# A change to a kernel

A Trainium2 kernel in raw Bass. Each change is traced through the code before it is run; then its result is given, and at the end why.

## The inputs

From the reference program:

~~~python
D_MODEL = 2048
BATCH = 1
SEQ = 256
DEPTH = 2
MLSTM_WIDTH = D_MODEL
MLSTM_HEADS = 4
MLSTM_HEAD_DIM = MLSTM_WIDTH // MLSTM_HEADS
CHUNK = 128
QK_CONV = 5
FGATE_BIAS_LO = 3.0
FGATE_BIAS_HI = 6.0
CONV_WIDTH = D_MODEL
CONV_KERNEL = 31
EPS = 1e-6
_SIZES = (MLSTM_WIDTH,) * 5 + (4 * MLSTM_HEADS,) + (CONV_WIDTH,) * 3 + (D_MODEL,) * 2
N_IN = int(sum(_SIZES))
_OFFSETS = tuple(int(o) for o in np.cumsum(_SIZES)[:-1])
GATE_OFFSET = 5 * MLSTM_WIDTH
kernel_name = "bidir_mlstm_conformer_conv_gated_hybrid"
_drawn_inputs = setup_inputs
def setup_inputs(seed: int = 0) -> dict:
    key = jax.random.key(seed)
    ks = jax.random.split(key, 16)
    f32 = jnp.float32
    L, D, H = DEPTH, D_MODEL, MLSTM_HEADS
    nrm = lambda k, shape, scale: scale * jax.random.normal(k, shape, f32)
    x = nrm(ks[0], (BATCH, SEQ, D), 1.0)
    norm_w = 1.0 + nrm(ks[1], (L, D), 0.02)
    w_in = nrm(ks[2], (L, D, N_IN), D ** -0.5)
    b_in = nrm(ks[3], (L, N_IN), 0.02)
    f_bias = jnp.linspace(FGATE_BIAS_LO, FGATE_BIAS_HI, H, dtype=f32)
    b_in = b_in.at[:, GATE_OFFSET + H:GATE_OFFSET + 2 * H].add(f_bias)
    b_in = b_in.at[:, GATE_OFFSET + 3 * H:GATE_OFFSET + 4 * H].add(f_bias)
    qk_conv_w = nrm(ks[4], (L, QK_CONV, 2 * MLSTM_WIDTH), QK_CONV ** -0.5)
    mlstm_norm_w = 1.0 + nrm(ks[5], (L, MLSTM_WIDTH), 0.02)
    w_a = nrm(ks[6], (L, MLSTM_WIDTH, D), MLSTM_WIDTH ** -0.5)
    dw_w = nrm(ks[7], (L, CONV_KERNEL, CONV_WIDTH), CONV_KERNEL ** -0.5)
    dw_b = nrm(ks[8], (L, CONV_WIDTH), 0.02)
    ln_w = 1.0 + nrm(ks[9], (L, CONV_WIDTH), 0.02)
    ln_b = nrm(ks[10], (L, CONV_WIDTH), 0.02)
    w_b = nrm(ks[11], (L, CONV_WIDTH, D), CONV_WIDTH ** -0.5)
    w_out = nrm(ks[12], (L, D, D), D ** -0.5)
    final_norm_w = 1.0 + nrm(ks[13], (D,), 0.02)
    return {"x": x, "norm_w": norm_w, "w_in": w_in, "b_in": b_in,
            "qk_conv_w": qk_conv_w, "mlstm_norm_w": mlstm_norm_w, "w_a": w_a,
            "dw_w": dw_w, "dw_b": dw_b, "ln_w": ln_w, "ln_b": ln_b, "w_b": w_b,
            "w_out": w_out, "final_norm_w": final_norm_w}
def setup_inputs(seed=0):
    import zlib
    import numpy as np
    out = dict(_drawn_inputs(seed))
    spreads = {}
    factors = {'norm_w': 3.038,
     'mlstm_norm_w': 6.278,
     'dw_b': 5.337,
     'ln_w': 8.0,
     'ln_b': 8.0,
     'final_norm_w': 2.778}
    for name, (base, spread) in spreads.items():
        noise = np.random.default_rng([zlib.crc32(name.encode()), seed]).standard_normal(out[name].shape)
        drawn = base * np.exp(spread * noise) if base else spread * noise
        out[name] = __import__('jax').numpy.asarray(drawn.astype(out[name].dtype))
    for name, factor in factors.items():
        out[name] = (out[name] * factor).astype(out[name].dtype)
    return out
~~~

## The kernel

This version passes the check below. Parts that the changes do not touch are left out, as marked.

~~~python
from contextlib import ExitStack
import concourse.bass as bass
from concourse import mybir
F32 = mybir.dt.float32
F32R = mybir.dt.float32r
ALU = mybir.AluOpType
ACT = mybir.ActivationFunctionType
ds = bass.ds
P = 128
L = 2
D = 2048
S = 256
ST = S // P
KT = D // P
H = 4
HT = KT // H
DH = D // H
# ... lines 18 to 21 left out
SKEW = 112
EPS = 1e-6
NG = 4 * H
# ... lines 25 to 30 stand in the diff
N_GLU, N_HEAD, N_GA, N_ZB, N_GB, N_OUT = KT, 10 * H, KT, KT // 2, KT, KT // 2
AT_GLU = 0
AT_HEAD = AT_GLU + N_GLU
# ... lines 34 to 37 left out
NP = AT_OUT + N_OUT
# ... lines 39 to 41 left out
DW_W = QK_W + QK_TAPS * 2 * KT
MNORM_W, DW_B, LN_W, LN_B = (DW_W + (DW_TAPS + i) * KT for i in range(4))
PARS = LN_B + KT
# ... lines 45 to 51 stand in the diff
        self.eng, self.sem, self.base, self.k, self.outer = eng, sem, 0, 0, []
    def mark(self, instruction):
        instruction.then_inc(self.sem, 1)
        self.k += 1
    def wait(self, back=0):
        self.eng.wait_ge(self.sem, self.base + (self.k - back))
# ... lines 58 to 64 left out
def build_trunk(nc, x, norm_w, w_in, b_in, qk_conv_w, mlstm_norm_w, w_a, dw_w, dw_b,
                ln_w, ln_b, w_b, w_out, final_norm_w, out):
    with ExitStack() as ctx:
        def sb(name, shape, dt=F32):
            return ctx.enter_context(nc.sbuf_tensor(name, shape, dt))
        def sem(name):
            return ctx.enter_context(nc.semaphore(name))
        X = sb("X", [P, KT, S])
        Hs = sb("Hs", [P, KT, 2 * S], F32R)
        YC = sb("YC", [P, KT, 2 * S], F32R)
        sb("SKEW", [P, SKEW])
        RAW = sb("RAW", [P, QC, KQ, PC])
        W = sb("W", [P, QC, 2, KQ, PC], F32R)
        CP = sb("CP", [P, KT * CW + PAD])
        M = sb("M", [P, KT, S])
        HEAD = sb("HEAD", [P, KT, S])
        QB = sb("QB", [P, HT, S])
        EW = sb("EW", [P, HT, S])
        QPAD = sb("QPAD", [P, 2, S + QK_TAPS - 1])
        T = sb("T", [P, 2, 2, S])
        ROWS = sb("ROWS", [2 * H, 2, S])
        ACC = sb("ACC", [P, 2, S])
        CWT = sb("CWT", [P, 2, DW_TAPS + 1])
        RR = sb("RR", [P, S])
        PAR = sb("PAR", [P, L * PARS + KT])
        IDENT = sb("IDENT", [P, P])
        ONES = sb("ONES", [P, P])
        GBIAS = sb("GBIAS", [2 * NG, L])
        SEL = sb("SEL", [2 * NG, NG])
        GC = sb("GC", [P, ST, 4, 2 * H])
        CCOL = sb("CCOL", [P, ST, 2 * H])
# ... lines 96 to 101 stand in the diff
        K_, V_, SO_ = (HEAD[:, HT * i:HT * (i + 1), :] for i in (0, 2, 3))
        VS = V_.rearrange("p (s a) b -> p s (a b)", s=ST)
        VB = HEAD[:, HT:HT + 2, :].rearrange("p a b -> p (a b)")
        KV_ = K_
# ... lines 106 to 112 stand in the diff
        ps = ctx.enter_context(nc.psum_tensor("ps", [P, 4, 2 * S], F32))
        px = ctx.enter_context(nc.psum_tensor("px", [P, 4, 2 * S], F32))
        x_rows_in = [sem(f"x_rows_in{i}") for i in range(2)]
# ... lines 116 to 131 left out
        squared = sem("squared")
        sq_added = sem("sq_added")
# ... lines 134 to 140 left out
        gates_mm, gates_low = sem("gates_mm"), sem("gates_low")
        gates_made, gates_turned = sem("gates_made"), sem("gates_turned")
        gcols_made, grows_mm = sem("gcols_made"), sem("grows_mm")
        f_abs, f_exp, f_log = sem("f_abs"), sem("f_exp"), sem("f_log")
# ... lines 145 to 151 stand in the diff
        pw_made, pw_summed = sem("pw_made"), sem("pw_summed")
        dens, dens_inv, dens_spread = sem("dens"), sem("dens_inv"), sem("dens_spread")
        a_made = sem("a_made")
# ... lines 155 to 170 left out
        y_turned = sem("y_turned")
        y_rows = [sem(f"y_rows{s}") for s in range(ST)]
        stored = sem("stored")
# ... lines 174 to 179 left out
        def param_rows(row, src):
            n, done = src.shape[1], 0
            while done < n:
                at = row + done
                k = min(n - done, P - at % P)
                row_loads.append((PROWS[at % P:at % P + k, ds(at // P, L, PBLK), :],
# ... lines 186 to 209 left out
        def _(sp):
            norm_rows, norm_src = row_loads[0]
            sp.dma_start(norm_rows, norm_src).then_inc(nw_in, 16)
            def load_x(i):
                cols = slice(i * D // 2, (i + 1) * D // 2)
                sp.dma_start(XROWS[:, :, cols], x.rearrange("b (s p) d -> p (b s) d", p=P)[:, :, cols]
                             ).then_inc(x_rows_in[i], 16)
            def load_quarter(w, l, col, n, c):
                sp.wait_ge(lo_made, n * QC + (c + 1))
# ... lines 219 to 228 left out
            for dst, src in row_loads[1:]:
                sp.dma_start(dst, src).then_inc(rows_in, 16)
            sp.wait_ge(gbias_clear, 1)
            sp.dma_start(GBIAS[0:NG, :], b_in[:, GATE0:GATE0 + NG].rearrange("l g -> g l"),
                         allow_slow_non_contiguous=True).then_inc(bias_in, 16)
            for l in range(L):
                if l > 0:
                    load_pair(w_in_v, l, GLU_A, l * NP)
                if l == 0:
                    sp.wait_ge(x_turned, 8)
                    sp.wait_ge(x_summed, 2 * ST)
                else:
                    sp.wait_ge(m_lo, l * 4)
                sp.dma_start(GW, w_in_v[l, :, :, GATE0:GATE0 + NG]).then_inc(gate_in, 16)
# ... lines 243 to 247 left out
                for h in range(0, H):
                    n = l * NP + AT_HEAD + h * 10
                    sp.wait_ge(v_made, l * H + h + 1)
                    sp.dma_start(VB, b_in[l:l + 1, h * DH + V_T * P:h * DH + V_T * P + DH].partition_broadcast(P)
                                 ).then_inc(v_bias_in, 16)
                    for i, first in enumerate((K_T, Q_T, V_T, O_T, Z_T)):
# ... lines 254 to 261 left out
                for j in range(0, N_GB // 2):
                    n = l * NP + AT_GB + j * 2
                    load_pair(w_in_v, l, j * PC + G_B, n)
# ... lines 265 to 277 stand in the diff
            steps.mark(nc.gpsimd.memset(IDENT[:], 0.0))
            steps.wait()
            nc.gpsimd.affine_select(out=IDENT[:], in_=IDENT[:], compare_op=ALU.not_equal, fill=1.0,
# ... lines 281 to 286 left out
            for d in (5, 7):
                pool.wait_ge(x_copied, d + 1)
                for t in range(2):
                    i = nc.gpsimd.tensor_scalar(HEAD[:, 2 * d + t, :], X[:, 2 * d + t, :],
                                                NW[:, 2 * d + t:2 * d + t + 1], None, ALU.mult)
                i.then_inc(xw_late, 1)
            pool.wait_ge(rows_turned, 1)
            steps.mark(nc.gpsimd.memset(CP[:, 0:KT * CW].rearrange("p (t c) -> p t c", c=CW)
                                        [:, :, 0:PAD], 0.0))
# ... lines 296 to 302 stand in the diff
                    pool.sem_inc(heads_seen, 1)
                    for d in range(2):
                        sign = 1 - 2 * d
                        w = EW[:, 2 * d:2 * d + 2, :]
# ... lines 307 to 311 left out
                    nc.gpsimd.tensor_tensor(out=VS, in0=VS,
                                            in1=VB.unsqueeze(1).to_broadcast([P, ST, DH]),
                                            op=ALU.add).then_inc(v_made, 1)
        @block.scalar
        def _(act):
# ... lines 317 to 320 left out
            def low_half(n, k, bias=None):
# ... lines 322 to 324 left out
                if bias is None:
                    nc.scalar.copy(T[:, q, :, :], ps[:, 2 * q:2 * q + 2, S:2 * S]
                                   ).then_inc(low_out, 1)
                    return
                for t in range(2):
                    i = nc.scalar.activation(T[:, q, t, :], ps[:, 2 * q + t, S:2 * S], ACT.Identity,
                                             bias=bias(t))
                i.then_inc(low_out, 1)
            def split_rest(n, k, first=1, last=QC):
                for c in range(first, last):
# ... lines 335 to 338 left out
            def square_duo(l, d):
                act.wait_ge(sq_added, l * (N_OUT - 1) + (d + 1))
                q = d % 2
                nc.scalar.activation(EW[:, 2 * q:2 * q + 2, :], X[:, 2 * d:2 * d + 2, :], ACT.Square
                                     ).then_inc(squared, 1)
            def weigh_duo(l, d, column):
                for t in range(2):
                    i = nc.scalar.activation(HEAD[:, 2 * d + t, :], X[:, 2 * d + t, :], ACT.Identity,
                                             scale=PAR[:, column + t:column + t + 1])
# ... lines 348 to 355 left out
            def square_rows(i):
# ... lines 357 to 359 left out
                cols = slice(i * D // 2, (i + 1) * D // 2)
                for s in range(ST):
                    at = i * ST + s
                    nc.scalar.activation(SQUARES[s], XROWS[:, s, cols], ACT.Square,
                                         accum_out=R4[:, at:at + 1]).then_inc(x_summed, 1)
            act.sem_inc(cb_lo, 1)
            act.sem_inc(v_made, 1)
            def root_rows():
                act.wait_ge(x_total, 1)
                root(R4[:, 0:ST], R4[:, 0:ST], rms_made)
# ... lines 370 to 387 left out
            for l in range(L):
# ... lines 389 to 393 left out
                def glu_bias(j, half):
                    return lambda t: par(l, j * 2 + (B_CONV + KT * half + t))
# ... lines 396 to 399 left out
                for g in range(3):
                    split_hi(n0 + 1, g + 1)
# ... lines 402 to 407 stand in the diff
                norm_high(3)
                if l == 0:
                    act.wait_ge(rows_turned, 1)
                    nc.scalar.copy(PAR[:], px[:].rearrange("p a b -> p (a b)")[:, 0:L * PARS + KT]
# ... lines 412 to 421 left out
                act.wait_ge(gates_mm, l + 1)
# ... lines 423 to 430 left out
                nc.scalar.activation(A_R, A_R, ACT.Exp, scale=-1.0).then_inc(f_exp, 1)
# ... lines 432 to 437 left out
                nc.scalar.activation(ROWS[:, 1, :], ROWS[:, 1, :], ACT.Exp)
# ... lines 439 to 445 left out
                with act.Fori(0, H) as h:
# ... lines 447 to 472 left out
                    nc.scalar.activation(EW[:], KV_, ACT.Square).then_inc(ht_sq, 1)
# ... lines 474 to 477 left out
                    nc.scalar.activation(R4[:, 0:ST], px[:, 0:ST, 0], ACT.Sqrt, bias=EPSC[:],
                                         scale=1.0 / DH).then_inc(ht_rms, 1)
# ... lines 480 to 489 left out
                    nc.scalar.copy(YC[:, ds(h * HT, HT), 0:S], KV_).then_inc(ya_hi, 1)
# ... lines 491 to 576 left out
                for d in range(N_OUT):
                    n = l * NP + AT_OUT
                    if d < N_OUT - 1 or l < L - 1:
                        split_rest(n, d, 0)
                    else:
                        nc.scalar.activation(R4[:, 2:3], EPSC[:], ACT.Sqrt)
                        act.wait_ge(sq_added, l * (N_OUT - 1) + (d + 1))
                        for t in range(2):
                            act.wait_ge(tile_out, t + 1)
                            nc.scalar.activation(EW[:, 2 + t, :], X[:, 2 * d + t, :], ACT.Square
                                                 ).then_inc(squared, 1)
                            nc.scalar.activation(HEAD[:, 2 * d + t, :], X[:, 2 * d + t, :], ACT.Identity,
                                                 scale=PAR[:, L * PARS + 2 * d + t:L * PARS + 2 * d + t + 1]
# ... lines 590 to 594 left out
                    if l < L - 1:
                        weighed_high(l + 1, d, xw_made, l * N_OUT + (d + 1))
                if l < L - 1:
                    nc.scalar.activation(R4[:, 2:3], EPSC[:], ACT.Sqrt)
            act.wait_ge(summed, L)
# ... lines 600 to 609 stand in the diff
            v = nc.vector
            def split_lo(n, c):
                dve.wait_ge(hi_made, n * QC + (c + 1))
                v.tensor_tensor(WL[:, c, :, :], RAW[:, c, :, :], WH[:, c, :, :].bitcast(F32),
                                ALU.subtract).then_inc(lo_made, 1)
            def pair_out(n, k, dst):
                dve.wait_ge(low_out, n + (k + 1))
                q = k % 2
                v.tensor_tensor(dst, ps[:, 2 * q:2 * q + 2, 0:S], T[:, q, :, :], ALU.add
# ... lines 619 to 623 left out
            v.memset(ONES[:], 1.0).then_inc(ones_made, 1)
            dve.sem_inc(lo_made, QC)
            dve.sem_inc(sq_added, 2)
            dve.sem_inc(m_sum, 1)
            dve.wait_ge(ident_made, 1)
            v.tensor_tensor(SEL[:], IDENT[0:2 * NG, 0:NG], IDENT[0:2 * NG, NG:2 * NG], ALU.add
# ... lines 630 to 632 left out
            steps.wait()
            dve.sem_inc(nw_made, 1)
            def weighed_low(at, d):
                dve.wait_ge(xw_hi, at * N_OUT + (d + 1))
                v.tensor_tensor(YC[:, 2 * d:2 * d + 2, S:2 * S], HEAD[:, 2 * d:2 * d + 2, :],
                                YC[:, 2 * d:2 * d + 2, 0:S].bitcast(F32), ALU.subtract
                                ).then_inc(xw_lo, 1)
            def copy_duo(d):
                dve.wait_ge(x_turned, d + 1)
                bank = ps[:, d, :] if d < 4 else px[:, d - 4, :]
                v.tensor_copy(X[:, 2 * d:2 * d + 2, :], bank.rearrange("p (b c) -> p b c", c=S)
                              ).then_inc(x_copied, 1)
            def weigh(d):
                dve.wait_ge(x_copied, d + 1)
                for t in range(2):
                    i = v.tensor_scalar(HEAD[:, 2 * d + t, :], X[:, 2 * d + t, :],
                                        NW[:, 2 * d + t:2 * d + t + 1], None, ALU.mult)
# ... lines 650 to 654 left out
            dve.sem_inc(pairs_out, 1)
# ... lines 656 to 661 left out
            dve.sem_inc(pairs_out, 1)
# ... lines 663 to 676 left out
            v.tensor_tensor(R4[:, 0:ST], R4[:, 0:ST], R4[:, ST:2 * ST], ALU.add).then_inc(x_total, 1)
            weighed_low(0, 6)
            split_lo(0, 3)
# ... lines 680 to 685 stand in the diff
                v.tensor_tensor(ACC[:], ACC[:], EW[:, 2 * q:2 * q + 2, :], ALU.add
                                ).then_inc(sq_added, 1)
            for l in range(L):
                n0 = l * NP
                def norm_group(g):
                    h = HEAD[:, 4 * g:4 * g + 4, :]
                    v.tensor_tensor(h, h, spread(RR[:], 4), ALU.mult).then_inc(h_made, 1)
                def norm_low(g):
                    dve.wait_ge(h_hi, l * 4 + (g + 1))
                    v.tensor_tensor(Hs[:, 4 * g:4 * g + 4, S:2 * S], HEAD[:, 4 * g:4 * g + 4, :],
                                    Hs[:, 4 * g:4 * g + 4, 0:S].bitcast(F32), ALU.subtract
                                    ).then_inc(h_lo, 1)
                def scaled_out(k, dst):
                    dve.wait_ge(low_out, n0 + (k + 1))
                    v.tensor_tensor(dst, ps[:, 2 * k:2 * k + 2, 0:S], T[:, k, :, :], ALU.add
                                    ).then_inc(pairs_out, 1)
                    dve.wait_ge(pairs_out, n0 + (k + 3))
                    i = v.tensor_tensor(dst, dst, spread(RR[:], 2), ALU.mult)
# ... lines 704 to 708 left out
                def conv_begin(tile):
                    steps.wait()
# ... lines 711 to 715 left out
                def conv_taps(tile, first, last):
                    for i in range(first, last):
                        k = taps[i]
                        for t in range(2):
                            steps.wait(1)
# ... lines 721 to 742 left out
                steps.wait()
# ... lines 744 to 768 left out
                steps.wait()
                steps.mark(v.tensor_tensor(GATES, GATES, RR[0:2 * NG, :], ALU.mult))
                steps.wait()
# ... lines 772 to 777 left out
                steps.wait()
# ... lines 779 to 789 left out
                steps.wait()
# ... lines 791 to 795 left out
                steps.wait()
                dve.wait_ge(f_log, l + 1)
                steps.mark(v.tensor_tensor(F_R, F_R, A_R, ALU.subtract))
                steps.wait()
                steps.mark(v.tensor_tensor_scan(G_R, F_R, Z_R, 0.0, ALU.add, ALU.add))
                steps.wait()
                steps.mark(v.tensor_tensor(C_R, I_R, G_R, ALU.subtract))
                steps.wait()
                steps.mark(v.tensor_tensor_scan(ROWS[:, 0, :], C_R, C_R, 0.0, ALU.max, ALU.max))
                steps.mark(v.tensor_copy(CB_R, C_R[:, ::-1]))
                steps.wait(1)
                steps.mark(v.scalar_tensor_tensor(out=N_R, in0=G_R, scalar=-1.0, in1=ROWS[:, 0, :],
                                                  op0=ALU.mult, op1=ALU.subtract))
                steps.wait()
                steps.mark(v.tensor_scalar(N_R, N_R, EXP_CAP, None, ALU.min))
                steps.wait()
                v.tensor_copy(ROWS[:, 1, :], N_R[:, ::-1]).then_inc(m_made, 1)
# ... lines 813 to 816 left out
                with dve.Fori(0, 2) as i:
# ... lines 818 to 821 left out
                    for j in range(3):
                        for k, dst, first, last in ((2 * j, QB[:, 0:2, :], 10 * j, 10 * j + 5),
# ... lines 824 to 830 left out
                            conv_taps(duo, first + 4, last)
# ... lines 832 to 839 left out
                steps.mark(v.tensor_copy(CCOL[:, :, H:2 * H], cc[:, :, 3 * H:4 * H]))
                ec = px[:, 3, 4 * ST * H:8 * ST * H].rearrange("p (s c) -> p s c", s=ST)
                for d in range(2):
# ... lines 843 to 855 stand in the diff
                    u = dve.snap(l * H + h)
                    duo = dve.snap(h * 2 + 4)
                    def with_taps(k, a, b, first=0):
# ... lines 859 to 863 left out
                    def narrow_conv(i, dst, first):
                        dve.wait_ge(pairs_out, n + (i + 3))
                        for tap in range(QK_TAPS):
                            for t in range(2):
                                src = QPAD[:, t, tap:tap + S]
                                w = par(l, h * HT + (QK_W + tap * 2 * KT + first + t))
                                if tap == 0:
                                    steps.mark(v.tensor_scalar(dst[:, t, :], src, w, None, ALU.mult))
                                    continue
                                steps.wait(1)
                                ins = v.scalar_tensor_tensor(out=dst[:, t, :], in0=src, scalar=w,
                                                             in1=dst[:, t, :], op0=ALU.mult,
                                                             op1=ALU.add)
# ... lines 877 to 883 left out
                    dve.wait_ge(m_spread, u + 1)
                    for d in range(2):
                        for st in range(ST):
                            i = v.tensor_scalar(EW[:, 2 * d + st, :], px[:, 1, d * S:(d + 1) * S],
                                                CCOL[:, st, ds(h + d * H, 1)], 0.0,
                                                ALU.subtract, ALU.max)
# ... lines 890 to 932 left out
                    steps.wait()
                    steps.mark(v.tensor_tensor(R4, R4, px[:, 1, 0:2 * ST], ALU.max))
                    steps.wait()
                    v.reciprocal(R4, R4).then_inc(dens_inv, 1)
# ... lines 937 to 944 left out
                    for d in range(2):
                        q = QB[:, 2 * d:2 * d + 2, :]
                        steps.mark(v.tensor_tensor(q, q, spread(px[:, 0, d * S:(d + 1) * S], 2),
                                                   ALU.mult))
                    steps.wait()
                    v.tensor_tensor(QB[:, 0:2, :], QB[:, 0:2, :], QB[:, 2:4, :], ALU.add
# ... lines 951 to 956 left out
                    v.tensor_tensor(KV_, px[:, 2:4, :].rearrange("p a (b c) -> p (a b) c", c=S), SO_,
                                    ALU.mult).then_inc(ht_made, 1)
# ... lines 959 to 961 left out
                    steps.mark(v.tensor_tensor(EW[:, 0:2, :], EW[:, 0:2, :], EW[:, 2:4, :], ALU.add))
                    steps.wait()
                    v.tensor_tensor(EW[:, 0, :], EW[:, 0, :], EW[:, 1, :], ALU.add
                                    ).then_inc(ht_added, 1)
                    split_lo(n + 9, 2)
                    conv_taps(duo, 26, 29)
                    split_lo(n + 9, 3)
# ... lines 969 to 975 stand in the diff
                    dve.wait_ge(ht_spread, u + 1)
                    steps.mark(v.tensor_tensor(KV_, KV_, spread(px[:, 0, S:2 * S], HT), ALU.mult))
# ... lines 978 to 980 left out
                    steps.wait()
                    for t in range(HT):
                        if t % 2 == 0:
                            dve.wait_ge(z_silu, u * 2 + (t // 2 + 1))
                        i = v.scalar_tensor_tensor(out=KV_[:, t, :], in0=KV_[:, t, :],
                                                   scalar=par(l, h * HT + (MNORM_W + t)),
                                                   in1=QB[:, t, :], op0=ALU.mult, op1=ALU.mult)
# ... lines 988 to 990 left out
                    v.tensor_tensor(YC[:, ds(h * HT, HT), S:2 * S], KV_,
                                    YC[:, ds(h * HT, HT), 0:S].bitcast(F32), ALU.subtract
# ... lines 993 to 1029 left out
                for g in range(1, 4):
                    steps.wait()
                    steps.mark(v.tensor_tensor(EW[:], conv_out(0, 4) if g == 1 else EW[:],
                                               conv_out(4 * g, 4), ALU.add))
                steps.wait()
# ... lines 1035 to 1042 left out
                steps.wait()
                for g in range(4):
                    v.tensor_tensor(conv_out(4 * g, 4), conv_out(4 * g, 4), spread(RR[:], 4),
                                    ALU.subtract).then_inc(centred, 1)
                    if g < 2:
                        split_lo(n + 2, g + 1)
                def add_c(g):
# ... lines 1050 to 1052 left out
                    v.tensor_tensor(EW[:], EW[:], QB[:], ALU.add).then_inc(c_added, 1)
# ... lines 1054 to 1069 left out
                steps.wait()
# ... lines 1071 to 1092 left out
                def add_b(tile, unit, n, k):
# ... lines 1094 to 1097 left out
                    steps.wait()
                    m = M[:, ds(tile, 2), :]
                    v.tensor_tensor(m, m, QB[:, 2:4, :], ALU.add).then_inc(m_sum, 1)
# ... lines 1101 to 1114 left out
                def merged_low(g):
                    dve.wait_ge(m_hi, l * 4 + (g + 1))
                    v.tensor_tensor(Hs[:, 4 * g:4 * g + 4, S:2 * S], M[:, 4 * g:4 * g + 4, :],
                                    Hs[:, 4 * g:4 * g + 4, 0:S].bitcast(F32), ALU.subtract
# ... lines 1119 to 1128 left out
                steps.mark(v.memset(ACC[:], 0.0))
                merged_low(3)
                steps.wait()
                split_lo(n, 3)
                def add_x(tile, n, k):
                    xt, q = X[:, ds(tile, 2), :], k % 2
                    dve.wait_ge(multiplied, n * QC + (k + 2) * QC)
                    v.tensor_tensor(xt, xt, ps[:, 2 * q:2 * q + 2, S:2 * S], ALU.add
                                    ).then_inc(low_out, 1)
                    dve.wait_ge(low_out, n + (k + 1))
                    v.tensor_tensor(xt, xt, ps[:, 2 * q:2 * q + 2, 0:S], ALU.add
                                    ).then_inc(pairs_out, 1)
                for d in range(N_OUT):
                    last = d == N_OUT - 1 and l == L - 1
                    if not last:
                        split_lo(n + (d + 1), 0)
                    if d > 0 and l < L - 1:
                        weighed_low(l + 1, d - 1)
                    if not last:
# ... lines 1148 to 1155 stand in the diff
                            v.tensor_tensor(xt, xt, ps[:, 2 + t, 0:S], ALU.add).then_inc(tile_out, 1)
                        continue
                    add_x(2 * d, n, d)
                    if d < N_OUT - 1:
                        add_squares(l, d, d % 2)
                if l < L - 1:
                    weighed_low(l + 1, N_OUT - 1)
            dve.wait_ge(rms_made, L + 1)
# ... lines 1164 to 1173 stand in the diff
            def multiply(n, k, act_in, made=None, base=0, size=KQ, late=None, at=QC - 1):
                q = k % 2
                for c in range(QC):
                    if c == at and late is not None:
# ... lines 1178 to 1181 left out
                    for kk in range(KQ):
# ... lines 1183 to 1185 left out
                        for t in range(2):
                            mm(ps[:, 2 * q + t, :], WH[:, c, kk, t * P:t * P + P], act_in[:, kt, :],
                               start=(kt == 0), stop=False)
                        for t in range(2):
                            i = mm(ps[:, 2 * q + t, S:2 * S], WL[:, c, kk, t * P:t * P + P],
                                   act_in[:, kt, 0:S], start=False, stop=(kt == KT - 1))
                    i.then_inc(multiplied, 1)
            def multiply_turned(n, k):
                q = k % 2
                for c in range(QC):
# ... lines 1196 to 1198 left out
                    for kk in range(KQ):
                        kt = c * KQ + kk
                        for s in range(ST):
                            bank = ps[:, 2 * q + s, :].rearrange("p (a b) -> p a b", a=2)
                            mm(bank, Hs[:, kt, s * P:(s + 1) * P], W[:, c, :, kk, :],
                               start=(kt == 0), stop=False)
                            i = mm(bank[:, 1, :], Hs[:, kt, S + s * P:S + (s + 1) * P],
                                   W[:, c, 0, kk, :], start=False, stop=(kt == KT - 1))
                    i.then_inc(multiplied, 1)
            pe.sem_inc(multiplied, QC)
# ... lines 1209 to 1212 left out
            for half, bank in enumerate((ps, px)):
                pe.wait_ge(x_rows_in[half], 16)
                if half == 1:
                    pe.wait_ge(nw_made, 1)
                for t in range(KT // 2):
                    for s in range(ST):
                        at = (t % 2) * S + s * P
# ... lines 1220 to 1224 left out
            def turn_params():
                pe.wait_ge(rows_in, 16 * (len(row_loads) - 1))
                pe.wait_ge(h_made, 1)
                for b in range(L * PBLK + 1):
                    rows = P if b < L * PBLK else KT
# ... lines 1230 to 1237 left out
            def column_sums(bank, tiles, first=True, last=True):
                for s in range(ST):
                    for t, tile in enumerate(tiles):
                        i = mm(bank[:, s, 0:1], tile[:, s * P:(s + 1) * P], ONES[:, 0:1],
                               start=(first and t == 0), stop=(last and t == len(tiles) - 1))
                return i
# ... lines 1244 to 1249 left out
            for l in range(L):
# ... lines 1251 to 1255 left out
                def sum_squares():
                    pe.wait_ge(sq_added, (l - 1) * (N_OUT - 1) + (N_OUT + 1))
                    pe.wait_ge(squared, l * N_OUT)
                    sum_channels(0, [ACC[:, t, :] for t in range(2)] + [EW[:, t, :] for t in range(2, 4)],
                                 summed)
                if l == 0:
                    multiply(n0, 0, YC, xw_lo, 0, 2, late=first_scale)
                    multiply(n0, 1, YC, late=turn_params, at=2)
                    pe.wait_ge(par_made, 1)
                else:
                    multiply(n0, 0, YC, xw_lo, l * N_OUT, 2, late=sum_squares, at=2)
# ... lines 1267 to 1269 left out
                for k in range(KT):
                    i = mm(px[0:2 * NG, 0, :], GS[:, k, :, :].rearrange("p a g -> p (a g)"), YC[:, k, :],
                           start=(k == 0), stop=(k == KT - 1))
                i.then_inc(gates_mm, 1)
                def turn_gates():
                    pe.wait_ge(sel_made, 1)
                    pe.wait_ge(gates_made, l + 1)
                    for s in range(ST):
                        i = mm(px[:, s, 0:NG], GATES[:, s * P:(s + 1) * P], SEL[:],
# ... lines 1279 to 1282 left out
                for kind in range(2):
                    for s in range(ST):
                        dst = px[0:2 * H, 2, kind * S + s * P:kind * S + (s + 1) * P]
                        mm(dst, GC[:, s, 2 * kind, :], IDENT[:], start=True, stop=False)
                        i = mm(dst, GC[:, ST - 1 - s, 2 * kind + 1, :], IDENT[:, ::-1],
                               start=False, stop=True)
                i.then_inc(grows_mm, 1)
                multiply(n0, 3, Hs)
                with pe.Fori(2, N_GLU // 2) as j:
# ... lines 1292 to 1297 stand in the diff
                        at = (b // 2) * 4 * ST * H + s * 4 * H + (b % 2) * 2 * H
                        i = mm(px[:, 3, at:at + 2 * H], rows[:, s * P:(s + 1) * P],
                               IDENT[0:2 * H, 0:2 * H], start=True, stop=True)
                i.then_inc(ccol_mm, 1)
                with pe.Fori(0, H) as h:
                    n = pe.snap(l * NP + AT_HEAD + h * 10)
                    u = pe.snap(l * H + h)
                    def spread_rms():
# ... lines 1306 to 1316 stand in the diff
                    pe.wait_ge(qk_silu, u * 4 + 4)
                    for s in range(ST):
                        for k in range(HT):
                            i = mm(px[:, 0, s * S:(s + 1) * S], K_[:, k, s * P:(s + 1) * P],
# ... lines 1321 to 1324 left out
                    for d in range(2):
                        for lt in range(ST):
                            i = mm(px[:, 1, d * ST + lt:d * ST + lt + 1],
                                   EW[:, d, lt * P:(lt + 1) * P], ONES[:, 0:1],
# ... lines 1329 to 1332 left out
                    spread_columns(0, 0, R4, dens_spread)
# ... lines 1334 to 1336 left out
                    for k in range(HT):
                        for s in range(ST):
                            i = mm(px[:, 2 + k // 2, (k % 2) * S:(k % 2 + 1) * S],
# ... lines 1340 to 1344 left out
                    column_sums(px, [EW[:, 0, :]]).then_inc(ht_summed, 1)
# ... lines 1346 to 1353 left out
                sum_channels(0, [EW[:, t, :] for t in range(2)], mean_mm)
# ... lines 1355 to 1357 left out
                sum_channels(1, [EW[:, t, :] for t in range(2)], c_summed)
# ... lines 1359 to 1367 left out
                with pe.Fori(0, N_OUT // 2 - l // (L - 1)) as j:
# ... lines 1369 to 1371 left out
            def multiply_by_tile(n, act_in):
                for t in range(2):
                    for c in range(QC):
# ... lines 1375 to 1377 left out
                        for kk in range(KQ):
                            kt = c * KQ + kk
                            mm(ps[:, 2 + t, :], WH[:, c, kk, t * P:t * P + P], act_in[:, kt, :],
                               start=(kt == 0), stop=False)
                            i = mm(ps[:, 2 + t, S:2 * S], WL[:, c, kk, t * P:t * P + P],
                                   act_in[:, kt, 0:S], start=False, stop=(kt == KT - 1))
                    i.then_inc(tile_done, 1)
            multiply(L * NP - 2, 0, Hs)
            multiply_by_tile(L * NP - 1, Hs)
            def turn_y(bank, s, first, last):
                for t in range(first, last):
# ... lines 1389 to 1405 stand in the diff
        "ln_w", "ln_b", "w_b", "w_out", "final_norm_w"]
_OUT = ((1, S, D), "float32")
def kernel(**inputs):
# ... lines 1409 to 1424 left out
~~~

## The check

Each version is built for the chip and then run in the instruction-level simulator with its race detector on. The run must end, and the outputs must be finite and agree with the reference within bounds. A version can fail by a data race, a semaphore race, a deadlock, NaN or inf, wrong values, a read of memory that it has not written, or a refusal by the build. The simulator fills memory that was never written with NaN and refuses most reads of bytes that still belong to an earlier tile.

## Change 1, to the kernel above

~~~diff
--- before.py
+++ after.py
@@ -25,6 +25,8 @@
 GATE0 = 5 * D
 GLU_A, GLU_B, Z_B, G_A, G_B = (GATE0 + NG + i * D for i in range(5))
 EXP_CAP = 88.0
+LOW_AT = 32
+MROWS = LOW_AT + 2 * H
 QC = 4
 KQ = KT // QC
 PC = 2 * P
@@ -45,7 +47,8 @@
 PBLK = PARS // P
 assert PBLK * P == PARS
 Q_T, K_T, V_T, O_T, Z_T = (i * KT for i in range(5))
-Y_SPLIT = 10
+Y_PARTS = ((slice(0, D // 4), slice(D // 4, D // 2), slice(D // 2, D)),
+           (slice(D // 2, 3 * D // 4), slice(3 * D // 4, D), slice(0, D // 2)))
 HEAD_STEPS = 108
 class Steps:
     def __init__(self, eng, sem):
@@ -96,6 +99,8 @@
         ECOL = sb("ECOL", [P, 2, H, ST])
         R4 = sb("R4", [P, 2 * ST])[:]
         EPSC = sb("EPSC", [P, 1])
+        HSEL = sb("HSEL", [MROWS, H], F32R)
+        MASK = sb("MASK", [2 * H, 2])
         NW = sb("NW", [P, KT])
         GS = sb("GS", [P, KT, 2, NG], F32R)
         WH, WL = W[:, :, 0, :, :], W[:, :, 1, :, :]
@@ -106,7 +111,7 @@
         GW = M[:, 2 * HT, :].rearrange("p (k g) -> p k g", k=KT)
         GLOW, GATES = M[0:2 * NG, 2 * HT + 1, :], M[0:2 * NG, 2 * HT + 2, :]
         F_R, A_R, I_R, G_R, C_R, CB_R, Z_R, N_R = (M[0:2 * H, i, :] for i in range(8))
-        RS = EW[0:2 * H, 0:2, :]
+        MR = GS[0:MROWS, :, :, :].rearrange("p k a g -> p (k a g)")
         XROWS = M[:, :, :].rearrange("p (s a) b -> p s (a b)", s=ST)
         SQUARES = tuple(b[:].rearrange("p a b -> p (a b)") for b in (EW, QB))
         PROWS = CP[:, 0:(L * PBLK + 1) * P].rearrange("p (b c) -> p b c", c=P)
@@ -145,7 +150,8 @@
         m_made, rows_made, ccol_mm = sem("m_made"), sem("rows_made"), sem("ccol_mm")
         glu_sig = sem("glu_sig")
         qk_summed, qk_silu = sem("qk_summed"), sem("qk_silu")
-        rs_made = sem("rs_made")
+        mask_made, hsel_made, mr_clear, mr_made = (sem("mask_made"), sem("hsel_made"),
+                                                   sem("mr_clear"), sem("mr_made"))
         scores, m_spread, e_spread = sem("scores"), sem("m_spread"), sem("e_spread")
         e_ready, exp_made, masked = sem("e_ready"), sem("exp_made"), sem("masked")
         heads_seen = sem("heads_seen")
@@ -265,13 +271,12 @@
                     load_pair(w_b_v, l, j * PC, n + 1)
                 for j in range(0, N_OUT):
                     load_pair(w_out_v, l, j * PC, l * NP + AT_OUT + j)
-            for i in range(2):
+            for i in range(3):
                 for s in range(ST):
                     sp.wait_ge(y_rows[s], i + 1)
-                    half = i if s == 0 else 1 - i
-                    cols = slice(half * D // 2, (half + 1) * D // 2)
+                    cols = Y_PARTS[s][i]
                     sp.dma_start(out_v[:, s, cols], XROWS[:, s, cols]).then_inc(stored, 16)
-            sp.wait_ge(stored, 2 * 16 * ST)
+            sp.wait_ge(stored, 3 * 16 * ST)
         @block.gpsimd
         def _(pool):
             steps = Steps(pool, pool_steps)
@@ -296,7 +301,15 @@
             steps.mark(nc.gpsimd.memset(CP[:, KT * CW:], 0.0))
             steps.wait()
             pool.sem_inc(pads_made, 1)
+            for d in range(2):
+                steps.mark(nc.gpsimd.memset(MASK[:, d:d + 1], float(d)))
+                steps.wait()
+                steps.mark(nc.gpsimd.memset(MASK[0:H, d:d + 1], float(1 - d)))
+            steps.wait()
+            pool.sem_inc(mask_made, 1)
             for l in range(L):
+                pool.wait_ge(gates_mm, l + 1)
+                nc.gpsimd.memset(MR.bitcast(F32), 0.0).then_inc(mr_clear, 1)
                 with pool.Fori(0, H) as h:
                     u = pool.snap(l * H + h)
                     pool.wait_ge(exp_made, u + 1)
@@ -402,6 +415,8 @@
                     norm_high(g)
                     if g == 0:
                         act.wait_ge(gate_in, l * 16 + 16)
+                        if l > 0:
+                            act.wait_ge(m_spread, l * H)
                         nc.scalar.copy(GS[:, :, 0, :], GW).then_inc(gw_hi, 1)
                 low_half(n0, 0)
                 split_hi(n0 + 2, 0)
@@ -600,10 +615,10 @@
             root(ps[:, 0:ST, 0], R4[:, 0:ST], rms_made)
             act.wait_ge(inv_made, 2)
             for i in range(2):
-                act.wait_ge(y_turned, i + 3)
-                cols = slice((1 - i) * D // 2, (2 - i) * D // 2)
-                nc.scalar.activation(XROWS[:, 1, cols], ps[:].rearrange("p a b -> p (a b)")[:, cols],
-                                     ACT.Identity, scale=R4[:, 1:2]).then_inc(y_rows[1], 1)
+                act.wait_ge(y_turned, 2 * i + 2)
+                for cols in Y_PARTS[1][2 * i:2 * i + 2 - i]:
+                    nc.scalar.activation(XROWS[:, 1, cols], ps[:].rearrange("p a b -> p (a b)")[:, cols],
+                                         ACT.Identity, scale=R4[:, 1:2]).then_inc(y_rows[1], 1)
         @block.vector
         def _(dve):
             steps = Steps(dve, dve_steps)
@@ -680,6 +695,13 @@
             weighed_low(0, 7)
             dve.wait_ge(rms_made, 1)
             v.reciprocal(R4[:, 0:ST], R4[:, 0:ST]).then_inc(inv_made, 1)
+            steps.mark(v.tensor_tensor(HSEL[:], IDENT[0:MROWS, 0:H], IDENT[0:MROWS, H:2 * H], ALU.add))
+            for at in (LOW_AT, LOW_AT + H):
+                steps.wait()
+                steps.mark(v.tensor_tensor(HSEL[:], HSEL[:].bitcast(F32), IDENT[0:MROWS, at:at + H],
+                                           ALU.add))
+            steps.wait()
+            dve.sem_inc(hsel_made, 1)
             def add_squares(l, d, q):
                 dve.wait_ge(squared, l * N_OUT + (d + 1))
                 dve.wait_ge(sq_added, l * (N_OUT - 1) + (d + 2))
@@ -843,13 +865,18 @@
                     steps.mark(v.tensor_copy(
                         ECOL[:, d, :, :].rearrange("p h s -> p s h"),
                         ec[:, :, 3 * d * H:(3 * d + 1) * H]))
-                def one_head_rows(h):
-                    v.tensor_scalar(RS[:, 0, :], ROWS[:, 0, :], IDENT[0:2 * H, ds(h, 1)],
-                                    None, ALU.mult)
-                    v.tensor_scalar(RS[:, 1, :], ROWS[:, 0, ::-1],
-                                    IDENT[0:2 * H, ds(h + H, 1)], None, ALU.mult
-                                    ).then_inc(rs_made, 1)
-                one_head_rows(0)
+                dve.wait_ge(mr_clear, l + 1)
+                dve.wait_ge(mask_made, 1)
+                for d, rows in enumerate((ROWS[:, 0, :], ROWS[:, 0, ::-1])):
+                    steps.mark(v.tensor_scalar(MR[0:2 * H, d * S:(d + 1) * S], rows, MASK[:, d:d + 1],
+                                               None, ALU.mult))
+                steps.wait()
+                for d, rows in enumerate((ROWS[:, 0, :], ROWS[:, 0, ::-1])):
+                    i = v.scalar_tensor_tensor(out=MR[LOW_AT:MROWS, d * S:(d + 1) * S], in0=rows,
+                                               scalar=MASK[:, d:d + 1],
+                                               in1=MR[0:2 * H, d * S:(d + 1) * S].bitcast(F32),
+                                               op0=ALU.mult, op1=ALU.subtract)
+                i.then_inc(mr_made, 1)
                 with dve.Fori(0, H) as h:
                     steps.enter(h, HEAD_STEPS)
                     n = dve.snap(l * NP + AT_HEAD + h * 10)
@@ -969,7 +996,6 @@
                     pair_out(n, 8, QB[:, 0:2, :])
                     dve.wait_ge(ht_rms, u + 1)
                     v.reciprocal(R4[:, 0:ST], R4[:, 0:ST]).then_inc(ht_inv, 1)
-                    one_head_rows(h + 1)
                     split_lo(n + 10, 0)
                     conv_taps(duo, 29, DW_TAPS)
                     split_lo(n + 10, 1)
@@ -1148,8 +1174,16 @@
                         for c in range(1, QC):
                             split_lo(n + (d + 1), c)
                     if last:
+                        dve.wait_ge(sq_added, l * (N_OUT - 1) + (N_OUT + 1))
+                        v.tensor_tensor(ACC[:, 0, :], ACC[:, 0, :], ACC[:, 1, :], ALU.add
+                                        ).then_inc(sq_added, 1)
                         for t in range(2):
                             xt = X[:, 2 * d + t, :]
+                            if t == 1:
+                                dve.wait_ge(sq_added, l * (N_OUT - 1) + (N_OUT + 2))
+                                dve.wait_ge(squared, L * N_OUT)
+                                v.tensor_tensor(ACC[:, 0, :], ACC[:, 0, :], EW[:, 2, :], ALU.add
+                                                ).then_inc(sq_added, 1)
                             dve.wait_ge(tile_done, t + 1)
                             v.tensor_tensor(xt, xt, ps[:, 2 + t, S:2 * S], ALU.add).then_inc(tile_low, 1)
                             dve.wait_ge(tile_low, t + 1)
@@ -1164,10 +1198,10 @@
             v.reciprocal(R4[:, 0:ST], R4[:, 0:ST]).then_inc(inv_made, 1)
             dve.wait_ge(inv_made, 2)
             for i in range(2):
-                dve.wait_ge(y_turned, i + 1)
-                cols = slice(i * D // 2, (i + 1) * D // 2)
-                v.tensor_scalar(XROWS[:, 0, cols], px[:].rearrange("p a b -> p (a b)")[:, cols],
-                                R4[:, 0:1], None, ALU.mult).then_inc(y_rows[0], 1)
+                dve.wait_ge(y_turned, 2 * i + 1)
+                for cols in Y_PARTS[0][2 * i:2 * i + 2 - i]:
+                    v.tensor_scalar(XROWS[:, 0, cols], px[:].rearrange("p a b -> p (a b)")[:, cols],
+                                    R4[:, 0:1], None, ALU.mult).then_inc(y_rows[0], 1)
         @block.tensor
         def _(pe):
             mm = nc.tensor.matmul
@@ -1292,6 +1326,7 @@
                     n = pe.snap(l * NP + j * 2)
                     multiply(n, 0, Hs)
                     multiply(n, 1, Hs)
+                pe.wait_ge(hsel_made, 1)
                 pe.wait_ge(rows_made, l + 1)
                 for s in range(ST):
                     for b, rows in enumerate((C_R, CB_R, N_R, ROWS[:, 1, :])):
@@ -1306,11 +1341,9 @@
                         pe.wait_ge(ht_inv, u + 1)
                         spread_columns(0, S, R4[:, 0:ST], ht_spread)
                     multiply(n, 0, Hs)
-                    pe.wait_ge(rs_made, u + (l + 1))
-                    for d in range(2):
-                        i = mm(px[:, 1, d * S:(d + 1) * S], ONES[0:2 * H, :], RS[:, d, :],
-                               start=True, stop=True)
-                    i.then_inc(m_spread, 1)
+                    pe.wait_ge(mr_made, l + 1)
+                    mm(px[:, 1, :], HSEL[:, ds(h, 1)].to_broadcast([MROWS, P]), MR,
+                       start=True, stop=True).then_inc(m_spread, 1)
                     for k in range(1, 4):
                         multiply(n, k, Hs)
                     multiply_turned(n, 4)
@@ -1389,17 +1422,15 @@
                     i = nc.tensor.transpose(bank[:, t // 4, (t % 4) * P:(t % 4 + 1) * P],
                                             HEAD[:, t, s * P:(s + 1) * P], IDENT[:])
                 return i
+            pe.wait_ge(sq_added, (L - 1) * (N_OUT - 1) + (N_OUT + 3))
+            column_sums(ps, [ACC[:, 0, :]], last=False)
             pe.wait_ge(xw_made, L * N_OUT - 1)
             turn_y(px, 0, 0, KT // 2).then_inc(y_turned, 1)
-            turn_y(px, 0, KT // 2, KT - 2)
-            pe.wait_ge(sq_added, (L - 1) * (N_OUT - 1) + (N_OUT + 1))
-            pe.wait_ge(squared, L * N_OUT)
-            column_sums(ps, [ACC[:, t, :] for t in range(2)] + [EW[:, 2, :]], last=False)
             pe.wait_ge(squared, L * N_OUT + 1)
             column_sums(ps, [EW[:, 3, :]], first=False).then_inc(summed, 1)
             pe.wait_ge(xw_made, L * N_OUT + 1)
-            turn_y(px, 0, KT - 2, KT).then_inc(y_turned, 1)
             turn_y(ps, 1, KT // 2, KT).then_inc(y_turned, 1)
+            turn_y(px, 0, KT // 2, KT).then_inc(y_turned, 1)
             pe.wait_ge(rms_made, L + 1)
             turn_y(ps, 1, 0, KT // 2).then_inc(y_turned, 1)
 _INS = ["x", "norm_w", "w_in", "b_in", "qk_conv_w", "mlstm_norm_w", "w_a", "dw_w", "dw_b",
~~~

### Trace

1. Diff, in order.
 - Constants: `LOW_AT = 32`, `MROWS = 40`; `Y_SPLIT` becomes `Y_PARTS`.
 - SBUF: new `HSEL` [40,4] F32R and `MASK` [8,2]; `RS` (on EW) goes; `MR` is a view of GS.
 - Semaphores: `rs_made` goes; `mask_made`, `hsel_made`, `mr_clear`, `mr_made` arrive.
 - SP: six output stores, `stored` 96.
 - Pool: MASK memsets; per-layer clear of MR.
 - ScalarE: `m_spread` wait before the GS copy; tail in `Y_PARTS`.
 - VectorE: builds HSEL and MR, drops `one_head_rows`, extra ACC folds, tail.
 - PE: `hsel_made` wait, one px bank 1 matmul per head, reordered tail.

2. Space. With one `PAD` of 15 shared between rows (`CP` is `KT*CW+PAD`, its last piece cleared separately), CW = 271 is inferred.
 - X 16384, Hs and YC 65536, SKEW 448, RAW 16384, W 32768, CP 17404, M and HEAD 32768: 181692.
 - QB and EW 8192, QPAD 2080, T 4096, ROWS and ACC 4096, CWT 256, RR 1024: 201436.
 - PARS is 176 norm and bias columns + 720 = 896, so 1808 words, 7232 B. IDENT and ONES 1024, small tensors 508, GS 2048: 212248.
 - The Trainium skill's SBUF page gives 224 − 16 KiB, about 208 KiB. HSEL adds 16 B and MASK 8 B: 212272. It fits, with some 500 B for padding.

3. Shape of `MR`. GS is 16·2·16 = 512 words per partition, so `MR` is [40,512], exactly 2·S. Matmul: stationary [40,128] by step-0 broadcast, moving [40,512], output one 2 KiB bank. Both operands are F32R. Legal on size. Whether the builder objects to `memset(MR.bitcast(F32), 0.0)` feeding an F32R matmul is not shown; zero is exact in either format.

4. Values. MASK column 0: all 0, then rows 0:4 become 1. Column 1: all 1, then rows 0:4 become 0. A `steps.wait()` separates each overlapping pair, and another precedes `mask_made`.
 - HSEL column h sums IDENT columns h, 4+h, 32+h, 36+h: ones at those four rows.
 - Head 0, d=0: rows 0 and 32 give hi + (x − hi) of ROWS row 0; rows 4 and 36 are masked to 0. d=1: rows 4 and 36 give reversed row 4.
 - Head 3: rows 3/35 and 7/39. This matches the old selection by `IDENT[.., h]` and `IDENT[.., h+H]`.
 - Partitions 8..31 have HSEL zero, but garbage there could still give NaN: the Pool memset covers 0:40, so they are 0.

5. Does the second MR write read hi too early? `steps.mark` twice, `steps.wait()`, then the two `scalar_tensor_tensor`. Its in0, in1 and scalar start at partition 0, the output at 32; the VectorE page warns about two SBUF inputs in different quadrants, and these share one. `mr_made` is attached to the last of the two in-order writes. HSEL's three writes are separated by waits and `hsel_made` follows a final wait. IDENT is ready through `ident_made`.

6. Sharing GS, l=0: Pool waits `gates_mm` 1, which the last GS matmul increments (PE completes in order). Memset, `mr_clear` 1, VectorE waits it, writes, `mr_made` 1, PE reads in heads 0..3, `m_spread` reaches 4. l=1: ScalarE waits `m_spread >= 4` before `nc.scalar.copy(GS[:, :, 0, :], GW)`; `gw_hi` follows that copy. The printed lines omit the low-half write of GS; its earlier need of the high half already ties it to this copy, though that line is left out. Pool waits `gates_mm` 2, after both halves were consumed. No cycle: `m_spread` 4 belongs wholly to layer 0.

7. Removing `rs_made` takes away a wait before the px bank 1 write. Does head h overwrite bank 1 while head h−1 is read? VectorE reads px[:,1] in the EW subtraction and in the `R4` max; then `steps.wait()` and the reciprocal to `dens_inv`. ScalarE reads px[:,0:2,0] and gives `ht_rms`; VectorE waits it and then gives `ht_inv`. PE's `spread_rms` waits `ht_inv, u + 1`; its call is in left-out lines, but VectorE needs `ht_spread, u + 1` in the same head, so it precedes the next head unless issued as its first `late` work, which still comes before bank 1's matmul. At h=0, `mr_made` stands where `one_head_rows(0)` stood, after the copies from px. EW loses a writer and a PE reader, so nothing new overlaps there. In particular the EW writes still wait on `m_spread`, and no longer follow any RS write.

8. `sq_added` in the tail. Start 2, seven per layer: 16 after layer 1's d=6. The new wait is 7+9 = 16; ACC fold gives 17; at t=1 the wait is 7+10 = 17, the add gives 18; PE waits 7+11 = 18. `squared`: 8 + 7 = 15, tile 0 gives 16, tile 1 gives 17. VectorE waits 16, PE waits 17. Tile 0's square needs `tile_out` 1, which VectorE gives at t=0 before it waits. PE has issued `multiply_by_tile` before its own wait. The chain ends.

9. Sums: PE writes ps banks 0 and 1 column 0 from ACC with `last=False`, then transposes into px banks 0,1, then adds EW[:,3] with start False. No start in ps banks 0,1 intervenes. Earlier VectorE reads of those banks (d=6 `add_x`) lie before the `sq_added` chain, through squares of X. The total is ACC0+ACC1+EW2+EW3, all once.

10. Output order. `y_turned` 1: px tiles 0..7 (banks 0,1). 2: ps tiles 8..15 (banks 2,3). 3: px tiles 8..15. 4: ps tiles 0..7, after `rms_made`, so the root has read its sums.
 - VectorE i=0 waits 1 and takes `[0:2]`, columns 0:512, 512:1024; i=1 waits 3 and takes `[2:3]`, 1024:2048.
 - ScalarE i=0 waits 2, columns 1024:1536, 1536:2048; i=1 waits 4, 0:1024.
 - Readers and PE's following writes are in other banks. ps banks 2,3 are overwritten only after `squared` 17, hence after `tile_out` 2.
 - SP reads `Y_PARTS[s][i]` at `y_rows` i+1: three each, six stores, 96. All 2048 columns per row block are covered.

11. Weighing. No fault remains in the printed lines. The riskiest access is MR on GS's bytes; `act.wait_ge(m_spread, l * H)` closes its reuse and `gates_mm` its clearing. Residual doubt lies with left-out wait lines and a builder rule on the F32-cleared F32R operand. The forecast is a pass.

Verdict before the run: it passes the check (chance of passing: 83 in 100).

### Result

The version was refused by the build.

~~~text
AssertionError: a register-held lhsT / LDWEIGHTS address is not supported with float32r operands
  line 1453, in kernel: build_trunk(nc, *args)
  line 1205, in build_trunk: @block.tensor
  line 1345, in _: mm(px[:, 1, :], HSEL[:, ds(h, 1)].to_broadcast([MROWS, P]), MR,
~~~

## Trying a fix

The message stops the build at line 1345, reached through line 1205: the matmul whose stationary operand is `HSEL[:, ds(h, 1)].to_broadcast([MROWS, P])`. Its `h` comes from `pe.Fori(0, H)`, so the lhsT start address is held in a register, and `HSEL` and `MR` are both F32R. That pair is refused. Step 3 weighed sizes and the broadcast, not the address. The line removed here used `ONES[0:2 * H, :]`, a fixed F32 address. The printed F32R matmuls take `W`, `Hs` and `GS` at fixed addresses.

A repair can supply head `h`'s selector at a fixed address before the matmul. VectorE can copy the column into a one-column F32R tensor, where a register offset serves as a source. That keeps `MR`, its high and low split and the single matmul. An F32 matmul would make the split pointless.

~~~diff
--- before.py
+++ after.py
@@ -101,4 +101,5 @@
         EPSC = sb("EPSC", [P, 1])
         HSEL = sb("HSEL", [MROWS, H], F32R)
+        HCOL = sb("HCOL", [MROWS, 1], F32R)
         MASK = sb("MASK", [2 * H, 2])
         NW = sb("NW", [P, KT])
@@ -153,4 +154,5 @@
         mask_made, hsel_made, mr_clear, mr_made = (sem("mask_made"), sem("hsel_made"),
                                                    sem("mr_clear"), sem("mr_made"))
+        hcol_made = sem("hcol_made")
         scores, m_spread, e_spread = sem("scores"), sem("m_spread"), sem("e_spread")
         e_ready, exp_made, masked = sem("e_ready"), sem("exp_made"), sem("masked")
@@ -880,4 +882,5 @@
                 with dve.Fori(0, H) as h:
                     steps.enter(h, HEAD_STEPS)
+                    v.tensor_copy(HCOL[:], HSEL[:, ds(h, 1)].bitcast(F32)).then_inc(hcol_made, 1)
                     n = dve.snap(l * NP + AT_HEAD + h * 10)
                     u = dve.snap(l * H + h)
@@ -1343,5 +1346,6 @@
                     multiply(n, 0, Hs)
                     pe.wait_ge(mr_made, l + 1)
-                    mm(px[:, 1, :], HSEL[:, ds(h, 1)].to_broadcast([MROWS, P]), MR,
+                    pe.wait_ge(hcol_made, u + 1)
+                    mm(px[:, 1, :], HCOL[:].to_broadcast([MROWS, P]), MR,
                        start=True, stop=True).then_inc(m_spread, 1)
                     for k in range(1, 4):
~~~

The stationary address is now fixed, so this refusal goes. `hcol_made` reaches `u + 1` before head `u` is read, and VectorE rewrites `HCOL` only after its wait for the previous head's `m_spread`, across layers too. `HEAD_STEPS` is unchanged because the copy is not marked. Space rises by 4 bytes before padding. The main risks are a further build rule on the zero-step F32R operand or on the F32 memset of `MR`, which the refusal would have hidden. Chance of passing: 72 in 100.

The patched version passed the check.

The run confirms the cause: with a fixed stationary address the build accepts the matmul, and the simulated run passes; the patched version was not run on a chip. The patch cures the fault for the check and keeps `MR`, its split and the single matmul. It gives up part of the change: each head again needs a VectorE write, the copy to `HCOL`, and a PE wait, `hcol_made`. The forecast's two worries, the zero-step operand and the memset, did not arise.

## Why change 1 failed

The rule comes from the build's own message and concerns a pair: register-held stationary address and float32r operands. In the patch it is the address that gives way. Under `pe.Fori` an index is a loop register, not a Python number. Before the change the selection by head was made on VectorE, through `IDENT[0:2 * H, ds(h, 1)]`, so the matmul into px bank 1 took only F32 operands at fixed addresses. Values and semaphore order play no part.

On a chip. The build refuses this version, so no program exists and nothing reaches a chip.

The trace in hindsight. Step 3 went wrong. It wrote "Both operands are F32R. Legal on size." It checked extents and dtype, and did not ask what kind of address `ds(h, 1)` gives under `pe.Fori`. The builder doubt went instead to `memset(MR.bitcast(F32), 0.0)`. The patched version keeps that memset, the F32R moving operand `MR` and the step-0 broadcast, so the check accepts all three once the address is fixed.

The printed code showed the contrast. The printed F32R weights, such as `WH[:, c, kk, t * P:t * P + P]`, are indexed by Python numbers. A register-offset F32R stationary operand was therefore new to the printed lines, which should have lowered the estimate of 83. The exact prohibition still had to be known from the builder.

Step 11 repeated the omission. Its sentence "No fault remains in the printed lines" is false, since the refused matmul is printed. It ranked the reuse of GS's bytes as riskiest and left its doubt with left-out waits and the F32-cleared operand.

Step 2 also has a slip that did not matter. The small tensors (`GBIAS`, `SEL`, `GC`, `CCOL`, `ECOL`, `R4`, `EPSC`, `NW`) take 8 + 64 + 256 + 64 + 64 + 16 + 4 + 64 = 540 B, not 508, so its total becomes 212304 B, which is still below about 212,800.

To carry over. When a change moves a hardware-loop index into a matmul's stationary operand, check the address kind together with the dtype: this builder refuses a register-held lhsT address with float32r operands.
